# A change to a kernel

A Trainium2 kernel in raw Bass. Each change is traced through the code before it is run; then its result is given, and at the end why.

## The inputs

From the reference program:

~~~python
D_MODEL = 1024
BATCH = 1
SEQ = 256
DEPTH = 2
MEM_LEN = 256
POOL_WIDTH = D_MODEL // 2
POOL_GROUPS = 4
POOL_WINDOWS = (2, 4, 8, 16)
POOL_GROUP_IN = POOL_WIDTH // POOL_GROUPS
POOL_GROUP_OUT = D_MODEL // POOL_GROUPS
CONV_WIDTH = D_MODEL // 2
CONV_KERNEL = 31
IN_COLS = POOL_WIDTH + 2 * CONV_WIDTH + 2 * D_MODEL
N_XHEADS = 4
XHEAD_DIM = D_MODEL // N_XHEADS
D_FF = 2816
N_EXPERTS = 8
TOP_K = 2
N_DENSE = (DEPTH + 1) // 2
N_MOE = DEPTH // 2
EPS = 1e-6
kernel_name = "hybrid_pool_conformer_xattn_moe_trunk"
_drawn_inputs = setup_inputs
def setup_inputs(seed: int = 0) -> dict:
    key = jax.random.key(seed)
    ks = iter(jax.random.split(key, 32))
    f32 = jnp.float32
    def w(shape, fan_in):
        return jax.random.normal(next(ks), shape, f32) * (fan_in ** -0.5)
    def gain(shape):
        return 1.0 + 0.01 * jax.random.normal(next(ks), shape, f32)
    def bias(shape):
        return 0.01 * jax.random.normal(next(ks), shape, f32)
    return {
        "x": jax.random.normal(next(ks), (BATCH, SEQ, D_MODEL), f32),
        "mem": jax.random.normal(next(ks), (BATCH, MEM_LEN, D_MODEL), f32),
        "g_mix": gain((DEPTH, D_MODEL)),
        "w_in": w((DEPTH, D_MODEL, IN_COLS), D_MODEL),
        "w_pool": w((DEPTH, POOL_GROUPS, POOL_GROUP_IN, POOL_GROUP_OUT), POOL_GROUP_IN),
        "pool_scale": 1.0 + 0.02 * jax.random.normal(next(ks), (DEPTH, D_MODEL), f32),
        "w_dw": w((DEPTH, CONV_KERNEL, 1, CONV_WIDTH), CONV_KERNEL),
        "b_dw": bias((DEPTH, CONV_WIDTH)),
        "conv_ln_g": gain((DEPTH, CONV_WIDTH)),
        "conv_ln_b": bias((DEPTH, CONV_WIDTH)),
        "w_conv_out": w((DEPTH, CONV_WIDTH, D_MODEL), CONV_WIDTH),
        "w_mix_out": w((DEPTH, D_MODEL, D_MODEL), D_MODEL),
        "g_xattn": gain((DEPTH, D_MODEL)),
        "g_mem": gain((DEPTH, D_MODEL)),
        "w_xq": w((DEPTH, D_MODEL, D_MODEL), D_MODEL),
        "w_xkv": w((DEPTH, D_MODEL, 2 * D_MODEL), D_MODEL),
        "w_xo": w((DEPTH, D_MODEL, D_MODEL), D_MODEL),
        "g_ffn": gain((DEPTH, D_MODEL)),
        "w_ffn_gu": w((N_DENSE, D_MODEL, 2 * D_FF), D_MODEL),
        "w_ffn_down": w((N_DENSE, D_FF, D_MODEL), D_FF),
        "w_router": w((N_MOE, D_MODEL, N_EXPERTS), D_MODEL),
        "b_router": bias((N_MOE, N_EXPERTS)),
        "w_moe_gu": w((N_MOE, N_EXPERTS, D_MODEL, 2 * D_FF), D_MODEL),
        "w_moe_down": w((N_MOE, N_EXPERTS, D_FF, D_MODEL), D_FF),
        "g_final": gain((D_MODEL,)),
    }
def setup_inputs(seed=0):
    import zlib
    import numpy as np
    out = dict(_drawn_inputs(seed))
    spreads = {}
    factors = {'g_mix': 3.067,
     'conv_ln_g': 6.317,
     'conv_ln_b': 4.026,
     'g_xattn': 8.0,
     'g_mem': 8.0,
     'g_final': 185.002,
     'g_ffn': 8.0,
     'b_router': 64.0}
    for name, (base, spread) in spreads.items():
        noise = np.random.default_rng([zlib.crc32(name.encode()), seed]).standard_normal(out[name].shape)
        drawn = base * np.exp(spread * noise) if base else spread * noise
        out[name] = jnp.asarray(drawn.astype(out[name].dtype))
    for name, factor in factors.items():
        out[name] = (out[name] * factor).astype(out[name].dtype)
    return out
~~~

## The kernel

This version passes the check below. Parts that the changes do not touch are left out, as marked.

~~~python
import math
from contextlib import ExitStack
import concourse.bass as bass
from concourse import mybir
F32 = mybir.dt.float32
F32R = mybir.dt.float32r
I32 = mybir.dt.int32
ALU = mybir.AluOpType
ACT = mybir.ActivationFunctionType
X_AXIS = mybir.AxisListType.X
P = 128
EPS = 1e-6
UNIT = 2048
RING_A = 4
RING_M = 11
# ... lines 16 to 19 left out
LIGHT = (1, 3, 5, 7)
LOOP_FROM = 6
SEGS = ((0, 512), (512, 512), (1024, 384))
class BankPlan:
    def __init__(self):
        self.used = [0] * 8
        self.of = {}
        self.before = {}
        self.last = [None] * 8
    def add(self, label, bank):
# ... lines 30 to 32 left out
        self.before[label], self.last[bank] = self.last[bank], label
# ... lines 34 to 68 left out
def trunk(nc, x, mem, g_mix, w_in, w_pool, pool_scale, w_dw, b_dw, conv_ln_g, conv_ln_b, w_conv_out,
          w_mix_out, g_xattn, g_mem, w_xq, w_xkv, w_xo, g_ffn, w_ffn_gu, w_ffn_down, w_router,
          b_router, w_moe_gu, w_moe_down, g_final, out):
    DEPTH, D = g_mix.shape
    S = x.shape[1]
    KC = D // P
# ... lines 75 to 77 left out
    TAPS = w_dw.shape[1]
# ... lines 79 to 83 left out
    FF = w_ffn_down.shape[1]
    FB = 256
    NB = FF // FB
    NE = w_moe_gu.shape[1]
    VROWS = 4 * DEPTH * KC + DEPTH * KC + 3 * DEPTH * CC
    assert (D, S, CW, DEPTH, NE) == (1024, 256, 512, 2, 8) and NB * FB == FF and VROWS <= P
    units = stream_plan(DEPTH, NB)
    NA = len(units)
    index = {u: n for n, u in enumerate(units)}
    MW = [1024, 1024, 512, 256]
    MB = len(MW)
    assert sum(MW) == FF
# ... lines 96 to 98 left out
    piece = {bh: n for n, bh in enumerate(PIECES)}
    before_block = [sum(c < b for c, h in PIECES) for b in range(MB)]
    moe = expert_units(MW)
    NM = len(moe)
    NS = len(SEGS)
    assert NM % RING_M == 0 and NM % HL == 0
# ... lines 105 to 109 left out
    def plan_norm(kind, L, at=(4, 5, 6, 7), pieces=range(4)):
        for b in pieces:
            plan.add(("norm", norm_id(kind, L), b), at[b])
# ... lines 113 to 186 left out
    ROWS_BANK = (6, 1)
    SC_BANK = (0, 5, 2, 6)
    LIGHT_ROWS = (1, 4)
    LIGHT_G, LIGHT_U = (0, 5, 2), (1, 6, 7)
# ... lines 191 to 209 left out
    with ExitStack() as ctx:
# ... lines 211 to 214 left out
        bank = [ctx.enter_context(nc.psum_tensor(f"bank{b}", [P, 512], F32)) for b in range(8)]
# ... lines 216 to 225 left out
        QKV = RING_A * UNIT
        _, qTh, _, kTl, vl, arena = share(
            [("below", [P, QKV], F32), ("qTh", [P, 8, S], F32R), ("between", [P, 8, S], F32), ("kTl", [P, 8, S], F32R),
             ("vl", [P, NT, D], F32R)],
            [("arena", [P, RING_M * UNIT], F32)])
        raw = [arena[:, s * UNIT:(s + 1) * UNIT] for s in range(RING_M)]
        at = RING_A * UNIT
        def carve(n):
            nonlocal at
            at += n
            assert at <= RING_M * UNIT
            return arena[:, at - n:at]
# ... lines 238 to 258 left out
        WH = sb("WH", [P, HL, UNIT], F32R)
        WL = sb("WL", [P, HL, UNIT], F32R)
# ... lines 261 to 349 left out
        raw_landed = [sem(f"raw_landed{s}") for s in range(RING_M)]
        hi_ready, lo_ready, unit_used = sem("hi_ready"), sem("lo_ready"), sem("unit_used")
# ... lines 352 to 364 left out
            "pool_step", "pooled_hi", "pooled_lo", "zpool_ready", "conv_step"))
        cen_ready, csq_ready, csum, cstd, crstd, cnorm, csilu, s_hi, s_lo = (sem(n) for n in (
            "conv_centred", "conv_squared", "conv_chunks_summed", "conv_std", "conv_rstd", "conv_normed",
            "conv_silu", "s_hi", "s_lo"))
        pool_tail, gate_scaled = sem("pool_tail"), sem("gate_scaled")
        zc_ready, z_ready, z_hi, z_lo, x_add, kT_ready, v_ready, qT_ready = (sem(n) for n in (
            "zc_ready", "z_ready", "z_hi", "z_lo", "x_add", "kT_ready", "v_ready", "qT_ready"))
        k_hi, k_lo, v_hi, v_lo, q_hi, p_hi = (sem(n) for n in ("k_hi", "k_lo", "v_hi", "v_lo", "q_hi", "p_hi"))
        mx_ready, nmx_ready, p_exp, rden, p_norm, pT_ready, o_hi, o_lo = (sem(n) for n in (
            "mx_ready", "nmx_ready", "p_exp", "rden", "p_norm", "pT_ready", "o_hi", "o_lo"))
        silu_done, h_ready, hT_hi, hT_lo = (sem(n) for n in ("silu_done", "h_ready", "hT_hi", "hT_lo"))
        tab_ready, wrg_ready, xT_early, xT_late, route, ex_ready, sel_ready = (sem(n) for n in (
            "table_ready", "wrg_ready", "xT_early", "xT_late", "route", "ex_ready", "sel_ready"))
        zero_ready, rq_ready, tri_ready, top_ready, x_gained = (sem(n) for n in (
            "zero_ready", "rq_ready", "tri_ready", "top_ready", "x_gained"))
        zeros_set, xrows_zero, dispatch, xrows_out, xg_in, gate_pair = (sem(n) for n in (
            "zeros_set", "xrows_zeroed", "dispatch", "rows_dispatched", "rows_loaded",
            "gate_pair"))
        y_out, y_stored, early_go, early_in, early_add = (sem(n) for n in (
            "y_evicted", "y_stored", "early_go", "early_in", "early_added"))
        nit_ready, PM_ready, PM0_ready, PT_ready, g_hi, g_lo, out_ready, stored = (
            sem(n) for n in ("nit_ready", "PM_ready", "PM0_ready", "PT_ready", "gather_hi",
                             "gather_lo", "out_ready", "stored"))
        first_half, hi_half, lo_half, gmix_in, first_hi, first_lo = (sem(n) for n in (
            "first_half", "hi_half", "lo_half", "gmix_in", "first_hi", "first_lo"))
        gained, out_scaled = sem("gained"), sem("out_scaled")
        order_ready, first_rows, scatter_done = (sem(n) for n in ("order_ready", "first_rows", "scatter_done"))
        light_used, light_gu, light_y, light_silu, light_h, light_T, light_hT = (sem(n) for n in (
# ... lines 393 to 399 stand in the diff
        POOL_STEPS = 2 + 3 * CC
        def full(label):
            b, k = plan.of[label]
            return bank_full[b], k
        def upto(turn, each, first):
            return turn * each + first
        def heavy(turn, each, first):
            if isinstance(turn, int) and turn <= LOOP_FROM:
                return (turn + 1) // 2 * each + first
            return turn * each + (first - LOOP_FROM // 2 * each)
        def stored_before(turn):
            if isinstance(turn, int) and turn <= LOOP_FROM:
                return 16 * (turn + turn // 2 + 1)
            return turn * 16 + 16 * (LOOP_FROM // 2 + 1)
        def mfull(label, turn):
            b, k = per.of[label]
            return bank_full[b], heavy(turn, per.used[b], base[b] + k)
        def bk(label):
            return bank[plan.of[label][0]]
        def mbk(label):
            return bank[per.of[label][0]]
        def last_result(kind, L, j):
            if kind in ("a", "b", "pin", "gate", "k", "q"):
                return (kind, L, j)
            if kind == "wpool":
                return (kind, L, 3)
            if kind == "cout":
                return (kind, L, 2 * j + 1)
            if kind in ("mix", "xo", "v") and j % 2:
                return (kind, L, j // 2, NT - 1)
            if kind == "gu" and j % 2:
                return (kind, L, j // 2, NT - 1)
            if kind == "down" and j == NB - 1:
                return ("ffn", L, 1, NT - 1)
            return None
        n_used, used_at = 0, []
        for u in units:
            n_used += last_result(*u) is None
            used_at.append(n_used)
        used_base, n_used, moe_used = n_used, 0, []
        def moe_result(i):
            kind, b, q = moe[i]
            if kind in ("g", "u") and q == 3:
                return (kind, b, 1)
            if kind == "gu" and q == MW[b] // 128 - 1:
                return ("u", b, 0) if MW[b] == 512 else ("g", b, 0)
            return ("y", 1) if (kind, b) == ("down", MB - 1) else None
        for i in range(NM):
            n_used += moe_result(i) is None
            moe_used.append(n_used)
        used_per = n_used
        def through(n):
            label = last_result(*units[n])
            return full(label) if label else (unit_used, used_at[n])
        def mthrough(i, turn):
            off, label = i // NM, moe_result(i % NM)
            if label:
                b, k = per.of[label]
# ... lines 458 to 467 stand in the diff
        views = ((pu, 0), (s1, 0), (s2, 1), (s1, 0), (s2, 1))
        part = early_h[:, 0:512].rearrange("p (c s) -> p c s", c=2)
        XN = {("mix", 0): 0, ("mem", 0): 1, ("mix", 1): 2, ("ffn", 1): 3}
        def xadd(L, stage, i):
            return 12 * L + {"mix": 0, "xo": 4, "ffn": 8}[stage] + i + 1
        def read(label):
            kind, *r = label
            if kind in ("vec", "vec2"):
                return vec_ready, 1 if kind == "vec" else 4
            if kind == "chunk1":
                return ht_lo, 4 * norm_id("mix", r[0]) + 1
            if kind == "norm":
                N, b = r
                return (ht_hi if N == norm_id("mem", 0) else ht_lo), 4 * N + b + 1
            if kind == "xT":
                return (xT_early, r[0] + 1) if r[0] < 2 else (xT_late, r[0] - 1)
            if kind in ("logits", "rank", "count", "gather"):
                return {"logits": (sel_ready, 2),
                        "rank": (route, ROUTE_RANK), "count": (route, ROUTE_COUNT),
                        "gather": (g_lo, r[0] + 1 if r else 0)}[kind]
            L = r[0]
            if kind in ("mix", "xo", "ffn"):
                return x_add, xadd(L, kind, 2 * r[1] + r[2] if kind != "ffn" else 2 * r[2] + r[1])
            return {
                "a": lambda j: (cu_ready, 2 * L + j + 1),
                "b": lambda j: (sig_b, 2 * L + j + 1),
                "pin": lambda j: (pu_ready, 2 * L + j + 1),
                "gate": lambda j: (gate_ready, 8 * L + j + 1),
# ... lines 496 to 508 left out
        def mread(label, back, turn):
            kind, *r = label
            s, n, k = {
# ... lines 512 to 515 left out
                "rowsT": lambda b: (g_lo, 2, 4 + b + 1),
            }[kind](*r)
            return s, (upto if kind in ("y", "rowsT") else heavy)(turn, n, k - n * back)
# ... lines 519 to 521 left out
                return w_in[L].rearrange("(k p) n -> p k n", p=P)[:, :, c0:c0 + 256]
            if kind in ("k", "q"):
                w = w_xkv if kind == "k" else w_xq
                return w[L].rearrange("(k p) n -> p k n", p=P)[:, :, j * 256:j * 256 + 256]
            if kind == "wpool":
                return w_pool[L].rearrange("g p n -> p g n")
            if kind == "cout":
                return w_conv_out[L].rearrange("(k p) n -> p k n", p=P)[:, :, j * 512:j * 512 + 512]
            if kind in ("mix", "xo", "v"):
                w = {"mix": w_mix_out, "xo": w_xo, "v": w_xkv}[kind]
                c0 = (D if kind == "v" else 0) + (j // 2) * 512
                return w[L].rearrange("(k p) n -> p k n", p=P)[:, 4 * (j % 2):4 * (j % 2) + 4, c0:c0 + 512]
            if kind == "gu":
                return gu_src(w_ffn_gu[L // 2], j)
            return w_ffn_down[L // 2].rearrange("(b k p) n -> b p k n", k=2, p=P)[j]
        def gu_src(w, j):
            v = w.rearrange("(k p) (s f) -> p k s f", p=P, s=2)
            return v[:, 4 * (j % 2):4 * (j % 2) + 4, :, (j // 2) * FB:(j // 2) * FB + FB]
        def wdst(kind, slot):
            r = raw[slot]
            if kind in ("a", "b", "pin", "gate", "k", "q"):
                return r.rearrange("p (k n) -> p k n", k=8)
            if kind == "wpool":
                return r[:, 0:1024].rearrange("p (g n) -> p g n", g=4)
            if kind == "gu":
                return r.rearrange("p (k s f) -> p k s f", k=4, s=2)
            if kind == "down":
                return r.rearrange("p (k n) -> p k n", k=2)
# ... lines 550 to 555 stand in the diff
            at = LIGHT_ROWS if isinstance(turn, int) and turn in LIGHT else ROWS_BANK
            return bank[at[b]][:, :].rearrange("p (c s) -> p c s", c=4)
        def width(n):
            return 1024 if n < NA and units[n][0] == "wpool" else UNIT
        block = ctx.enter_context(nc.Block())
        @block.sync
        def _(sp):
            sp.dma_start(xs[:, 0, :], x[0].rearrange("(t p) d -> p t d", p=P)[:, 0]).then_inc(x_in[0], 16)
            sp.dma_start(rows[0:DEPTH * KC, 0, :], g_mix.rearrange("l (k p) -> (l k) p", p=P)).then_inc(gmix_in, 16)
            sp.dma_start(wdst("a", 0)[:, 0:4], wsrc(*units[0])[:, 0:4]).then_inc(first_half, 16)
            sp.dma_start(wdst("a", 0)[:, 4:8], wsrc(*units[0])[:, 4:8]).then_inc(raw_landed[0], 16)
            sp.dma_start(wdst("b", 1), wsrc(*units[1])).then_inc(raw_landed[1], 16)
            r = DEPTH * KC
            for src in (g_xattn, g_mem, g_ffn, pool_scale, b_dw, conv_ln_g, conv_ln_b):
                v = src.rearrange("l (k p) -> (l k) p", p=P)
                sp.dma_start(rows[r:r + v.shape[0], 0, :], v).then_inc(rows_in, 16)
                r += v.shape[0]
            sp.dma_start(rows[0:TAPS * CC, 1:1 + DEPTH, :],
                         w_dw.rearrange("l k o (c p) -> (k o c) l p", p=P)).then_inc(rows_in, 16)
            sp.dma_start(brow[:, :], b_router).then_inc(rows_in, 16)
            for n, (kind, L, j) in list(enumerate(units))[2:]:
                if n == 3:
                    sp.dma_start(mem_in, mem[0].rearrange("(t p) d -> p t d", p=P)).then_inc(mem_in_s, 16)
                if n >= RING_A:
                    sp.wait_ge(lo_ready, n - RING_A + 1)
                dst, src = wdst(kind, n % RING_A), wsrc(kind, L, j)
                if kind == "gu":
                    for s in range(2):
                        sp.dma_start(dst[:, :, s, :], src[:, :, s, :]).then_inc(raw_landed[n % RING_A], 16)
                else:
                    sp.dma_start(dst, src).then_inc(raw_landed[n % RING_A], 16)
            def load_expert_unit(e, i):
                kind, b, q = moe[i]
                s = i % RING_M
                if kind == "down":
                    if b < MB - 1:
                        w = w_moe_down[0].rearrange("e (b p k) n -> e b p (k n)", k=2, p=P)
                        src = w[bass.ds(e, 1), F0[b] // 256 + q].rearrange("o p n -> (o p) n")
                        sp.dma_start(raw[s], src).then_inc(raw_landed[s], 16)
                    else:
                        w = w_moe_down[0].rearrange("e (b k p) n -> e b p k n", k=2, p=P)
                        src = w[bass.ds(e, 1), F0[b] // 256 + q].rearrange("o p k n -> (o p) k n")
                        sp.dma_start(wdst("down", s), src).then_inc(raw_landed[s], 16)
                    return
                w = w_moe_gu[0].rearrange("e (k p) (s f) -> e p k s f", p=P, s=2)
                f0, fw = F0[b], MW[b]
                if kind == "gu":
                    ks = KC * 128 // fw
                    dst = raw[s].rearrange("p (k s f) -> p k s f", s=2, f=fw)
                    for h in range(2):
                        src = w[bass.ds(e, 1), :, ks * q:ks * q + ks, h, f0:f0 + fw].rearrange("o p k f -> (o p) k f")
                        sp.dma_start(dst[:, :, h, :], src).then_inc(raw_landed[s], 16)
                else:
# ... lines 609 to 618 stand in the diff
                    w = w_moe_down[0].rearrange("e (h f) n -> e f h n", h=2)
                    src = w[bass.ds(e, 1), half - P:half].rearrange("o p h n -> (o p) h n")
                    sp.dma_start(wdst("down", u), src).then_inc(light_landed[LIGHT_DOWN[u]], 16)
                    return
                f0 = u // 5 * half + u % 5 * 256
                src = w_moe_down[0][bass.ds(e, 1), f0:f0 + 256].rearrange("o (p k) n -> (o p) (k n)", k=2)
# ... lines 625 to 641 stand in the diff
                if i < RING_A:
                    sp.wait_ge(lo_ready, last_dense[i] + 1)
                elif i == RING_A:
                    sp.wait_ge(s_lo, CC * DEPTH)
                    sp.wait_ge(o_lo, 4 * DEPTH)
                load_expert_unit(0, i)
            def slot_free(i, turn):
                if i < RING_M:
                    i, turn = i + NM, turn - 1
                i -= RING_M
                if isinstance(turn, int) and turn in LIGHT:
                    sp.wait_ge(*light_through(2, i - NM + RING_M, LIGHT.index(turn)))
                else:
                    sp.wait_ge(lo_ready, heavy(turn, NM, NA + i + 1))
            def load_rows(e, turn, count=P):
                sp.wait_ge(g_lo, upto(turn, 2, 4))
                sp.dma_start(xg[0:count], xblock[bass.ds(e, 1), 0:count].rearrange("o p d -> (o p) d")
                             ).then_inc(xg_in, 16)
            def rows_of(turn):
                return HALF if turn in LIGHT else P
            def expert_at(i):
                return sp.value_load(order[0:1, i:i + 1], min_val=1, max_val=NE - 1)
            for i in range(RING_M, NM):
                sp.wait_ge(lo_ready, NA + i - RING_M + 1)
                load_expert_unit(0, i)
            sp.wait_ge(order_ready, 1)
            for turn in range(1, LOOP_FROM):
                e = expert_at(turn + 1)
# ... lines 670 to 672 left out
                for i in range(NM):
# ... lines 674 to 679 left out
            with sp.Fori(LOOP_FROM, n) as it:
                e = sp.value_load(order[0:1, bass.ds(it - LOOP_FROM, 1)], min_val=0, max_val=NE - 1)
                for i in range(NM):
                    if i < RING_M:
                        sp.wait_ge(*light_through(2, i, LIGHT.index(LOOP_FROM - 1)))
                        sp.wait_ge(lo_ready, heavy(it, NM, max(NA + i - RING_M + 1, LOOP_FROM // 2 * NM)))
                    else:
                        slot_free(i, it)
                    load_expert_unit(e, i)
                    if i == 22:
                        load_rows(it + 1, it)
            load_light_turn(expert_at(NE), n, LIGHT.index(NE - 1), True)
            sp.dma_start(fin_gain, g_final.rearrange("(o k p) -> o k p", o=1, p=P).to_broadcast([P, KC, P])
                         ).then_inc(gfin_in, 16)
            for r in range(1, 4):
                m, t = divmod(r, 2)
                sp.wait_ge(out_ready, r)
                sp.dma_start(out[0].rearrange("(t p) d -> p t d", p=P)[:, t, m * 512:m * 512 + 512],
                             xn[:, t, m * 512:m * 512 + 512]).then_inc(stored, 16)
            sp.wait_ge(stored, 4 * 16)
        LANDS = {"gu": 32}
        landed = [0] * RING_M
        dense_landed = []
        for n, (kind, L, j) in enumerate(units):
            landed[n % RING_A] += LANDS.get(kind, 16)
            dense_landed.append(landed[n % RING_A])
        landed_base = list(landed)
        moe_landed, per_slot = [], [0] * RING_M
        for i, (kind, b, q) in enumerate(moe):
            per_slot[i % RING_M] += LANDS.get(kind, 16)
            moe_landed.append(per_slot[i % RING_M])
# ... lines 711 to 721 stand in the diff
            g.memset(ident[:, :], 0.0).then_inc(c_id0, 1)
            g.memset(upper, 1.0).then_inc(c_id0, 1)
            g.memset(ones, 1.0).then_inc(c_one, 1)
            pool.wait_ge(c_id0, 2)
            g.affine_select(out=ident[:, :], in_=ident[:, :], compare_op=ALU.not_equal, fill=1.0, base=0,
                            pattern=[[-1, P]], channel_multiplier=1).then_inc(c_id, 1)
            g.affine_select(out=upper, in_=upper, compare_op=ALU.is_ge, fill=0.0, base=0,
                            pattern=[[1, P]], channel_multiplier=-1).then_inc(c_id, 1)
            g.iota(iota[:, :], pattern=[[1, P]], base=1, channel_multiplier=0,
                   allow_small_or_imprecise_dtypes=True).then_inc(c_iota, 1)
            g.iota(m16[:, :, :], pattern=[[0, CC], [1, PPAD]], base=1, channel_multiplier=0,
                   allow_small_or_imprecise_dtypes=True).then_inc(c_cnt0, 1)
            g.memset(cu[:, :, 0:PAD], 0.0).then_inc(c_pad, 1)
            g.memset(pu[:, :, 0:PPAD], 0.0).then_inc(c_pad, 1)
            pool.wait_ge(c_cnt0, 1)
            for c, w in enumerate(WINDOWS):
                g.tensor_scalar(m16[:, c, :], m16[:, c, :], float(w), None, ALU.min).then_inc(c_cnt0, 1)
            g.memset(zeros, 0.0).then_inc(zeros_set, 1)
            g.memset(mhalf[:, :], -0.5).then_inc(c_half, 1)
            g.memset(eps[:, :], EPS).then_inc(c_eps, 1)
            g.memset(tri[:, :, :], 1.0).then_inc(tri_ready, 1)
            pool.wait_ge(tri_ready, 1)
            g.affine_select(out=tri[:, :, :], in_=tri[:, :, :], compare_op=ALU.is_gt, fill=0.0, base=0,
                            pattern=[[-1, NE], [1, NE]], channel_multiplier=0).then_inc(tri_ready, 1)
            pool.wait_ge(c_half, 1)
            def rstd(N):
                pool.wait_ge(var_ready, N + 1)
                g.tensor_tensor(rs[:, N, :], vv[:, N, :], mhalf[:, :], ALU.pow).then_inc(rstd_ready, 1)
            rstd(norm_id("mix", 0))
            rstd(norm_id("mem", 0))
            for L in range(DEPTH):
# ... lines 753 to 757 left out
                for i in range(CC):
                    lag = 1 << i
                    (src, s0), (dst, d0) = views[i], views[i + 1]
                    pool.wait_ge(pool_step, o + 2 + i)
                    g.tensor_tensor(dst[:, i - d0:CC - d0, PPAD:PPAD + S], src[:, i - s0:CC - s0, PPAD:PPAD + S],
                                    src[:, i - s0:CC - s0, PPAD - lag:PPAD + S - lag],
# ... lines 764 to 824 left out
            for c, pick in enumerate((F1, F2)):
# ... lines 826 to 830 left out
            for j in range(2 * NT):
                g.indirect_dma_start(xrows[:, :], bass.IndirectOffsetOnAxis(dest[:, j:j + 1], 0), xn[:, j % NT, :],
                                     None).then_inc(xrows_out, 16)
            pool.wait_ge(xrows_out, 2 * NT * 16)
            pool.wait_ge(g_lo, 4)
# ... lines 836 to 858 left out
            pool.wait_ge(g_lo, upto(turn, 2, 4))
            pool.sem_inc(early_go, 1)
            pool.wait_ge(xrows_out, 2 * NT * 16)
            for j in range(2 * NT):
                pool.wait_ge(early_go, 1)
                g.indirect_dma_start(early[j], None, xrows[:, :], bass.IndirectOffsetOnAxis(origin[:, j:j + 1], 0)
# ... lines 865 to 867 left out
        def _(act):
            a = nc.scalar
            def hi(n):
                if n >= NA:
                    i = n - NA
                    act.wait_ge(raw_landed[i % RING_M], landed_base[i % RING_M] + moe_landed[i])
# ... lines 874 to 877 left out
                s = raw[n % RING_A] if n < NA else raw[(n - NA) % RING_M]
                a.activation(WH[:, n % HL, 0:width(n)], s[:, 0:width(n)], ACT.Copy).then_inc(hi_ready, 1)
            def squares(N, src, pieces, ready):
                for i, (m, t) in enumerate(pieces):
                    act.wait_ge(*ready(i, t))
                    ms = slice(m * 512, m * 512 + 512)
                    a.activation(xn[:, t, ms], src[:, t, ms], ACT.Square, scale=D ** -0.5,
# ... lines 885 to 906 left out
            def x_squares(kind, L, stage, m):
                squares(norm_id(kind, L), xs, BY_HALF[2 * m:2 * m + 2],
                        lambda i, t: (x_add, xadd(L, stage, 2 * m + i)))
# ... lines 910 to 952 left out
            for n, (kind, L, j) in enumerate(units):
                if n < NA - 1 and (kind, j) not in (("cout", 1), ("v", 2), ("v", 3)):
# ... lines 955 to 1053 left out
                if (kind, L, j) == ("xo", 1, 3):
                    squares(norm_id("ffn", 1), xs, BY_HALF[2:3], lambda i, t: (x_add, xadd(1, "xo", 2)))
                    hi(NA + 1)
# ... lines 1057 to 1084 left out
                if (kind, L, j) == ("xo", 1, 3):
# ... lines 1086 to 1090 left out
                    hi(NA + 2)
# ... lines 1092 to 1120 left out
            def gather_hi(banks, at_full):
                for b in banks:
# ... lines 1123 to 1134 left out
            def rows_hi(b, turn, rows_full, whole, half):
                act.wait_ge(*rows_full)
                if half:
# ... lines 1138 to 1141 left out
                    if not whole:
                        ins.then_inc(g_lo, 1)
                if whole:
                    a.activation(XH[:, 4 * b:4 * b + 4, 0:P], rows_T(b, turn), ACT.Copy).then_inc(g_hi, 1)
            def light_scalar(turn, nth, last=False):
                for j in range(NS):
                    act.wait_ge(light_gu, nth * 2 * NS + j + 1)
                    a.activation(light_sg(j), bank[LIGHT_G[j]][:, 0:SEGS[j][1]], ACT.Silu).then_inc(light_silu, 1)
                for j, (o, w) in enumerate(SEGS):
                    act.wait_ge(light_T, nth * NS + j + 1)
                    a.activation(hTf[:, o:o + w], bank[LIGHT_G[j]][:, 0:w], ACT.Copy).then_inc(light_hT, 1)
                if last:
# ... lines 1154 to 1156 left out
                else:
                    for b in range(2):
                        rows_hi(b, turn, (light_rows, 2 * nth + b + 1), True, False)
                act.wait_ge(y_stored, stored_before(turn))
                act.wait_ge(light_y, nth + 1)
                a.activation(ysb[:, 0:512], bank[3][:, :], ACT.Copy).then_inc(y_out, 2)
                if last:
                    return
                act.wait_ge(y_out, upto(turn, 2, 4))
# ... lines 1166 to 1168 left out
            def turn_scalar(turn, next_rows):
                def hi_m(i):
                    s = i % RING_M
                    act.wait_ge(*heavy_landed(i, turn))
                    act.wait_ge(*mthrough(i - HL, turn))
                    a.activation(WH[:, (NA + i) % HL, :], raw[s], ACT.Copy).then_inc(hi_ready, 1)
                def silu(b, h):
                    act.wait_ge(*mfull(("g", b, h), turn))
                    act.wait_ge(h_ready, heavy(turn, MP, 2 * NB + before_block[b]))
# ... lines 1178 to 1185 left out
                if not (isinstance(turn, int) and turn == 0):
                    for i in range(HL):
                        hi_m(i)
                for i, (kind, b, q) in enumerate(moe):
                    if i and i + 2 < NM:
# ... lines 1191 to 1203 left out
                    if (kind, b) == ("down", MB - 1):
# ... lines 1205 to 1209 left out
                        act.wait_ge(y_out, upto(turn, 2, 4))
                        if isinstance(turn, int) and turn == 0:
                            act.wait_ge(xrows_out, 2 * NT * 16)
                        act.dma_start(xblock[bass.ds(turn, 1)].rearrange("o p d -> (o p) d"), ysb[:, :]
                                      ).then_inc(y_stored, 16)
            for turn in range(LOOP_FROM):
# ... lines 1216 to 1221 left out
            with act.Fori(LOOP_FROM, n) as it:
                act.wait_ge(tab_ready, it - (LOOP_FROM - 1))
# ... lines 1224 to 1235 left out
        def _(dve):
# ... lines 1237 to 1239 left out
            def lo(n):
                dve.wait_ge(hi_ready, n + 1)
                s = raw[n % RING_A] if n < NA else raw[(n - NA) % RING_M]
                w = width(n)
                v.tensor_tensor(WL[:, n % HL, 0:w], s[:, 0:w], WH[:, n % HL, 0:w].bitcast(F32),
                                ALU.subtract).then_inc(lo_ready, 1)
            def lo_expert(i, half):
                if half == 0:
                    dve.wait_ge(hi_ready, NA + i + 1)
                hs = slice(half * 1024, half * 1024 + 1024)
                return v.tensor_tensor(WL[:, (NA + i) % HL, hs], raw[i][:, hs],
                                       WH[:, (NA + i) % HL, hs].bitcast(F32), ALU.subtract)
# ... lines 1252 to 1255 left out
            def norm_scale(N, src):
                norm_var(N)
                dve.wait_ge(rstd_ready, N + 1)
                for t in range(NT):
                    v.tensor_scalar(xn[:, t], src[:, t], rs[:, N, t:t + 1], None, ALU.mult).then_inc(xn_ready, 1)
# ... lines 1261 to 1281 left out
            def conv_taps(L, count):
                for _ in range(count):
# ... lines 1284 to 1286 left out
                    half, i = divmod(i, 2 * TAPS)
                    k, c = divmod(i, 2)
                    c += 2 * half
                    if k == 0:
                        if c % 2 == 0:
                            dve.wait_ge(cu_ready, 2 * L + half + 1)
# ... lines 1293 to 1299 left out
            def sum_chunks(src, done_so_far):
                v.tensor_tensor(part, src[:, 0:2, :], src[:, 2:4, :], ALU.add).then_inc(csum, 1)
# ... lines 1302 to 1342 left out
            def add_x(L, stage, kind, halves, tiles=range(NT)):
# ... lines 1344 to 1363 left out
            for b in range(4):
                mix_lo(0, b)
                if b == 1:
                    dve.wait_ge(hi_ready, 1)
                    v.tensor_tensor(WL[:, 0, 1024:2048], raw[0][:, 1024:2048], WH[:, 0, 1024:2048].bitcast(F32),
                                    ALU.subtract).then_inc(lo_ready, 1)
            lo(1)
            for n, (kind, L, j) in enumerate(units):
# ... lines 1372 to 1374 left out
                if n < NA - 1 and (kind, j) not in (("cout", 0), ("cout", 1), ("q", 0), ("v", 0), ("v", 2), ("v", 3)):
# ... lines 1376 to 1427 left out
                if (kind, j) == ("v", 2):
# ... lines 1429 to 1441 left out
                    for i, (w, w0) in enumerate(((s1, 0), (s2, 1))):
# ... lines 1443 to 1623 left out
            def gather_lo(banks, want):
                for b in banks:
# ... lines 1626 to 1630 left out
                    ins.then_inc(g_lo, 1)
# ... lines 1632 to 1636 left out
            lo_expert(1, 1).then_inc(lo_ready, 1)
            gather_lo((3,), lambda b: b + 1)
            lo(NA + 2)
# ... lines 1640 to 1664 left out
            def rows_lo(b, turn, whole, half):
                if not whole:
                    return
                dve.wait_ge(g_hi, upto(turn, 2, 4 + b + 1))
                v.tensor_tensor(XL[:, 4 * b:4 * b + 4, 0:P], rows_T(b, turn),
                                XH[:, 4 * b:4 * b + 4, 0:P].bitcast(F32), ALU.subtract).then_inc(g_lo, 1)
# ... lines 1671 to 1680 left out
            def light_vector(turn, nth, last=False):
                if last:
# ... lines 1683 to 1690 left out
                for j, (o, w) in enumerate(SEGS):
                    dve.wait_ge(light_silu, nth * NS + j + 1)
                    dve.wait_ge(light_gu, nth * 2 * NS + NS + j + 1)
                    v.tensor_tensor(light_sg(j), light_sg(j), bank[LIGHT_U[j]][:, 0:w], ALU.mult).then_inc(light_h, 1)
                if not last:
                    for b in range(2):
                        rows_lo(b, turn, True, False)
            def turn_vector(turn, next_rows):
                def lo_m(i):
                    dve.wait_ge(hi_ready, heavy(turn, NM, NA + i + 1))
                    v.tensor_tensor(WL[:, (NA + i) % HL, :], raw[i % RING_M],
                                    WH[:, (NA + i) % HL, :].bitcast(F32), ALU.subtract).then_inc(lo_ready, 1)
                def hT_lo_m(b):
                    for h in range(max(1, MW[b] // 512)):
                        hs = slice(h * 512, h * 512 + min(MW[b], 512))
                        dve.wait_ge(hT_hi, heavy(turn, MP, NB + 1 + piece[b, h] + 1))
                        v.tensor_tensor(hTlm[:, hs], mbk(("hT", b, h))[:, 0:min(MW[b], 512)], hThm[:, hs].bitcast(F32),
                                        ALU.subtract).then_inc(hT_lo, 1)
                def gated(b, h, label, up):
                    hs = slice(h * 512, h * 512 + min(MW[b], 512))
                    dve.wait_ge(silu_done, heavy(turn, MP, 2 * NB + piece[b, h] + 1))
                    dve.wait_ge(*mfull(label, turn))
                    v.tensor_tensor(hhm[:, hs], sgm[:, hs], up, ALU.mult).then_inc(h_ready, 1)
                if not (isinstance(turn, int) and turn == 0):
                    for i in range(HL):
                        lo_m(i)
                for i, (kind, b, q) in enumerate(moe):
                    if i and i + 2 < NM:
                        lo_m(i + 2)
                    if isinstance(turn, int) and turn == 0 and i < 4:
# ... lines 1721 to 1736 left out
            for turn in range(LOOP_FROM):
# ... lines 1738 to 1743 left out
            with dve.Fori(LOOP_FROM, n) as it:
# ... lines 1745 to 1767 left out
        def _(pe):
# ... lines 1769 to 1779 left out
            def split(n):
                pe.wait_ge(lo_ready, n + 1)
                return WH[:, n % HL, :], WL[:, n % HL, :]
            def to_feature_major(kind, L, src, ready, pieces=range(4)):
                for b in pieces:
                    label = ("norm", norm_id(kind, L), b)
                    ps = claim(label)
                    for c in range(2):
                        for t in range(NT):
                            pe.wait_ge(*ready(t))
                            k = 2 * b + c
                            ins = te.transpose(ps[:, c * S + t * P:c * S + t * P + P],
                                               src[:, t, k * P:k * P + P], ident[:, :])
# ... lines 1793 to 1804 left out
            def x_T(kind, L, stage, m):
                N, pieces = norm_id(kind, L), (2 * m, 2 * m + 1)
                ps = {b: claim(("norm", N, b)) for b in pieces}
                for t in range(NT):
                    pe.wait_ge(x_add, xadd(L, stage, 2 * m + t))
# ... lines 1810 to 1864 left out
            def first_unit(n, L):
# ... lines 1866 to 1868 left out
                for k in range(KC):
                    if k % 4 == 0:
                        pe.wait_ge(*((lo_half, 1) if k + n == 0 else (lo_ready, n + 1)))
# ... lines 1872 to 1979 left out
            def late_xT(i, t, chunks):
                ps = claim(("xT", i))
                for c, kk in enumerate(chunks):
# ... lines 1983 to 2008 left out
            for n, (kind, L, j) in enumerate(units):
# ... lines 2010 to 2176 left out
                    pe.wait_ge(PM0_ready, t + 1)
                    for c in range(2):
                        kk = 2 * b + c
                        ins = te.matmul(ps[:, c * 2 * P:c * 2 * P + P], xs[:, t, kk * P:kk * P + P], PM[:, t, :],
                                        start=(t, c) == (0, 0), stop=(t, c) == (NT - 1, 1), skip_group_check=True)
                done(ins, ("gather", b))
            for b in range(4):
                gather(b)
            def claim_m(label, turn):
                prev = per.before[label]
                back = prev is None
                prev = prev or per.last[per.of[label][0]]
                if not (back and prev[0] == "rowsT"):
                    pe.wait_ge(*mread(prev, back, turn))
                return mbk(label)
            def done_m(ins, label):
                ins.then_inc(bank_full[per.of[label][0]], 1)
            def rows_m(b, turn, ps):
                if isinstance(turn, int) and turn == 0:
                    pe.wait_ge(first_rows, 16)
                else:
                    pe.wait_ge(xg_in, upto(turn, 16, 0))
                for c in range(4):
                    ins = te.transpose(ps[:, c * P:c * P + P], xg[:, (4 * b + c) * P:(4 * b + c) * P + P],
                                       ident[:, :])
                return ins
            def light_tensor(turn, nth, last=False):
                def both(outs, lefts, rights, start, stop):
# ... lines 2205 to 2223 stand in the diff
                        f = c // 2 * 2 * P
                        cols = light_sg(j)[:, f + c % 2:f + 2 * P:2] if 4 * j + c < 10 else light_sg(j)[:, f:f + P]
                        ins = te.transpose(bank[LIGHT_G[j]][:, c * P:c * P + P], cols, ident[:, :])
                    ins.then_inc(light_T, 1)
                pe.wait_ge(y_out, upto(turn, 2, 2))
                for u in range(11):
                    if u in (0, 2, 4):
                        pe.wait_ge(light_hT, nth * NS + u // 2 + 1)
                    pe.wait_ge(*down_in(u, nth))
                    w = raw[u]
                    for k in range(2):
                        o = (2 * (u % 5) + k) * P + u // 5 * HALF if u < 10 else 10 * P + k * HALF
                        ins = both(bank[3], hTf[:, o:o + HALF],
                                   (w[:, k * 1024:k * 1024 + 512], w[:, k * 1024 + 512:k * 1024 + 1024]),
                                   (u, k) == (0, 0), (u, k) == (10, 1))
                    ins.then_inc(light_y if u == 10 else light_used, 1)
                    if u in (5, 7) and not last:
                        b = u // 2 - 2
                        rows_m(b, turn, bank[LIGHT_ROWS[b]]).then_inc(light_rows, 1)
                    if u == 7 and last:
                        pe.wait_ge(PM_ready, 1)
                        for t in range(NT):
                            ins = te.transpose(bank[LIGHT_ROWS[0]][:, t * P:t * P + P], PM[:, t, :], ident[:, :])
                        ins.then_inc(PT_turned, 1)
            def turn_tensor(turn, first=False):
                def hT_m(b):
                    for h in range(max(1, MW[b] // 512)):
                        pe.wait_ge(h_ready, heavy(turn, MP, 2 * NB + piece[b, h] + 1))
# ... lines 2252 to 2257 left out
                for i, (kind, b, q) in enumerate(moe):
                    if first and i < 4:
                        pe.wait_ge(g_lo, i + 1)
                    if first and i == 4:
                        for bb in (0, 5, 2, 3):
                            pe.wait_ge(*read(plan.last[bb]))
                    if not first and i == 0:
                        pe.wait_ge(g_lo, upto(turn, 2, 3))
                    if not first and i == 2:
                        pe.wait_ge(g_lo, upto(turn, 2, 4))
                    if kind == "down" and q % 2 == 0:
                        pe.wait_ge(hT_lo, heavy(turn, MP, NB + 1 + piece[b, q // 2] + 1))
                    pe.wait_ge(lo_ready, heavy(turn, NM, NA + i + 1))
                    wh, wl = WH[:, (NA + i) % HL, :], WL[:, (NA + i) % HL, :]
# ... lines 2272 to 2329 left out
            for turn in range(1, LOOP_FROM):
# ... lines 2331 to 2336 left out
            with pe.Fori(LOOP_FROM, n) as it:
# ... lines 2338 to 2340 left out
            pe.wait_ge(y_out, upto(n, 2, 4))
# ... lines 2342 to 2346 left out
_INS = ["x", "mem", "g_mix", "w_in", "w_pool", "pool_scale", "w_dw", "b_dw", "conv_ln_g", "conv_ln_b",
        "w_conv_out", "w_mix_out", "g_xattn", "g_mem", "w_xq", "w_xkv", "w_xo", "g_ffn", "w_ffn_gu",
        "w_ffn_down", "w_router", "b_router", "w_moe_gu", "w_moe_down", "g_final"]
# ... lines 2350 to 2363 left out
~~~

## The check

Each version is built for the chip and then run in the instruction-level simulator with its race detector on. The run must end, and the outputs must be finite and agree with the reference within bounds. A version can fail by a data race, a semaphore race, a deadlock, NaN or inf, wrong values, a read of memory that it has not written, or a refusal by the build. The simulator fills memory that was never written with NaN and refuses most reads of bytes that still belong to an earlier tile.

## Change 1, to the kernel above

~~~diff
--- before.py
+++ after.py
@@ -393,7 +393,7 @@
             "light_part_used", "light_gu_done", "light_y_done", "light_silu_done", "light_h_ready",
             "light_hT_turned", "light_hT_ready"))
         light_landed = [sem(f"light_landed{s}") for s in range(RING_M)]
-        LIGHT_DOWN = (0, 1, 2, 8, 3, 4, 5, 9, 6, 7, 10)
+        LIGHT_DOWN = (0, 4, 1, 5, 6, 2, 7, 8, 3, 9, 10)
         light_rows, PT_turned = sem("light_rows_turned"), sem("PT_turned")
         ROUTE_RANK, ROUTE_DIFF, ROUTE_COUNT, ROUTE_PICK, ROUTE_SORT = 9, 12, 13, 14, 24
         DISPATCH_STEPS = 41
@@ -458,10 +458,9 @@
                 return bank_full[b], heavy(turn, per.used[b], off * per.used[b] + base[b] + k)
             return unit_used, heavy(turn, used_per, off * used_per + used_base + moe_used[i % NM])
         def light_through(stage, k, nth):
-            last = k == (10 if stage == 2 else KC - 1)
-            if last:
-                return (light_y, nth + 1) if stage == 2 else (light_gu, nth * 2 * NS + stage * NS + NS)
-            return light_used, nth * 24 + 7 * stage + k + 1
+            if stage == 2:
+                return (light_y, nth + 1) if k == 10 else (light_used, nth * 17 + 7 + k + 1)
+            return (light_gu, nth * 2 * NS + 2 * NS) if k == KC - 1 else (light_used, nth * 17 + k + 1)
         xn_b = xn[:, :, :].rearrange("p t d -> p (t d)")
         s1 = xn_b[:, 0:W1].rearrange("p (c s) -> p c s", c=CC)
         s2 = xn_b[:, W1:W1 + W2].rearrange("p (c s) -> p c s", c=CC - 1)
@@ -550,6 +549,8 @@
             return r.rearrange("p (k n) -> p k n", k=4)
         def gathered(b):
             return bank[GATHER_BANK[b]][:, :].rearrange("p (c s) -> p c s", c=2)[:, :, 0:P]
+        def light_row(r):
+            return arena[:, r % 4 * 2 * FF:r % 4 * 2 * FF + 2 * FF]
         def light_sg(j):
             return (sgm[:, 0:512], sgm[:, 512:1024], hhm[:, 0:384])[j]
         def rows_T(b, turn):
@@ -609,10 +610,10 @@
                     h = 0 if kind == "g" else 1
                     src = w[bass.ds(e, 1), :, 2 * q:2 * q + 2, h, f0:f0 + fw].rearrange("o p k f -> (o p) k f")
                     sp.dma_start(raw[s].rearrange("p (k f) -> p k f", k=2), src).then_inc(raw_landed[s], 16)
-            def load_light_row(e, stage, r):
-                w = w_moe_gu[0].rearrange("e (k p) (s f) -> e k s p f", p=P, s=2)
-                src = w[bass.ds(e, 1), r, stage].rearrange("o p f -> (o p) f")
-                sp.dma_start(arena[:, r * FF:r * FF + FF], src).then_inc(light_landed[r], 16)
+            def load_light_row(e, r):
+                w = w_moe_gu[0].rearrange("e (k p) n -> e k p n", p=P)
+                src = w[bass.ds(e, 1), r].rearrange("o p n -> (o p) n")
+                sp.dma_start(light_row(r), src).then_inc(light_landed[r % 4], 16)
             def load_light_down(e, u):
                 half = FF // 2
                 if u == 10:
@@ -625,17 +626,17 @@
                 sp.dma_start(raw[u], src).then_inc(light_landed[LIGHT_DOWN[u]], 16)
             def load_light_turn(e, turn, nth, last=False):
                 for r in range(KC):
-                    u = (r * FF + FF - 1) // UNIT
-                    sp.wait_ge(lo_ready, heavy(turn, NM, max(NA - RING_M + u + 1, 0 if isinstance(turn, int) else
-                                                             LOOP_FROM // 2 * NM)))
-                    load_light_row(e, 0, r)
-                for r in range(KC):
-                    sp.wait_ge(*light_through(0, r, nth))
-                    load_light_row(e, 1, r)
-                    if r == 4 and not last:
+                    if r < 4:
+                        u = ((r + 1) * 2 * FF - 1) // UNIT
+                        sp.wait_ge(lo_ready, heavy(turn, NM, max(NA - RING_M + u + 1, 0 if isinstance(turn, int) else
+                                                                 LOOP_FROM // 2 * NM)))
+                    else:
+                        sp.wait_ge(*light_through(0, r - 4, nth))
+                    load_light_row(e, r)
+                    if r == 5 and not last:
                         load_rows(turn + 1, turn, rows_of(turn + 1))
                 for u in range(11):
-                    sp.wait_ge(*light_through(1, (u * UNIT + UNIT - 1) // FF, nth))
+                    sp.wait_ge(*light_through(0, 4 + (u * UNIT + UNIT - 1) // (2 * FF), nth))
                     load_light_down(e, u)
             last_dense = {i: max(n for n in range(NA) if n % RING_A == i) for i in range(RING_A)}
             for i in (0, 3, 1, 4, 5, 2, *range(6, RING_M)):
@@ -711,11 +712,11 @@
         def heavy_landed(i, turn):
             s = i % RING_M
             return raw_landed[s], heavy(turn, per_slot[s], landed_base[s] + moe_landed[i])
-        def row_in(stage, r, nth):
-            return light_landed[r], (48 * nth + 16 * stage) + 16
+        def row_in(r, nth):
+            return light_landed[r % 4], (48 * nth + r // 4 * 16) + 16
         def down_in(u, nth):
             s = LIGHT_DOWN[u]
-            return light_landed[s], 48 * nth + 48 if s < KC else 16 * nth + 16
+            return light_landed[s], 48 * nth + 48 if s < 4 else 16 * nth + 16
         @block.gpsimd
         def _(pool):
             g = nc.gpsimd
@@ -2205,19 +2206,19 @@
                     for r in range(2):
                         ins = te.matmul(outs[r * HALF:r * HALF + HALF], lefts, rights[r], start=start, stop=stop)
                     return ins
-                for stage, banks in enumerate((LIGHT_G, LIGHT_U)):
-                    for r in range(KC):
-                        if stage == 0 and r in (0, 4):
-                            pe.wait_ge(g_lo, upto(turn, 2, 3 + r // 4))
-                        pe.wait_ge(*row_in(stage, r, nth))
+                for r in range(KC):
+                    if r in (0, 4):
+                        pe.wait_ge(g_lo, upto(turn, 2, 3 + r // 4))
+                    pe.wait_ge(*row_in(r, nth))
+                    for half, banks in enumerate((LIGHT_G, LIGHT_U)):
+                        w_row = light_row(r)[:, half * FF:half * FF + FF]
                         for j, (o, w) in enumerate(SEGS):
-                            at = r * FF + o
                             ins = both(bank[banks[j]][:, 0:w], XF[:, r, P:P + HALF],
-                                       (arena[:, at:at + w], arena[:, at + FF // 2:at + FF // 2 + w]), r == 0, r == KC - 1)
+                                       (w_row[:, o:o + w], w_row[:, FF // 2 + o:FF // 2 + o + w]), r == 0, r == KC - 1)
                             if r == KC - 1:
                                 ins.then_inc(light_gu, 1)
-                        if r < KC - 1:
-                            ins.then_inc(light_used, 1)
+                    if r < KC - 1:
+                        ins.then_inc(light_used, 1)
                 for j, (o, w) in enumerate(SEGS):
                     pe.wait_ge(light_h, nth * NS + j + 1)
                     for c in range(w // P):
~~~

### Trace

1. Hunks in order.
 - `LIGHT_DOWN` gets a new permutation, so down loads 1 to 9 each move to another `light_landed` semaphore.
 - `light_through` counts 17 `light_used` per light turn, where it counted 24. All gate and up rows fall under one stage.
 - `light_row(r)` is new. It gives `arena` columns in four slots of `2 * FF` = 5632.
 - `load_light_row(e, r)` loads gate and up of one row chunk in one DMA and signals `light_landed[r % 4]`.
 - `load_light_turn` loads rows 0-3 against `lo_ready` and rows 4-7 against `light_through(0, r - 4, nth)`. `load_rows` moves to r == 5. The down loads wait on rows 4-7.
 - `row_in` and `down_in` get new thresholds.
 - `light_tensor` runs r outside and half inside, so banks `LIGHT_G` = (0, 5, 2) and `LIGHT_U` = (1, 6, 7) accumulate together.

2. Space and source shape. Four slots of 5632 make 22528 columns. `RING_M * UNIT` is 11 * 2048 = 22528, so slot 3 ends exactly at the end of the arena. The source view `"e (k p) n -> e k p n"`, indexed `[ds(e,1), r]`, gives [1, 128, 5632], and `"o p n -> (o p) n"` gives [128, 5632]. This matches `light_row(r)`. A gate half at columns 0..2815 and an up half at 2816..5631 match `half * FF`. Inside a half, `FF // 2 + o` with o + w up to 1408 ends at 2816. Every slice stays inside the row.

3. Do rows 0-3 overwrite raw expert data too early? For r = 0, u = 5631 // 2048 = 2. For r = 1, 2, 3, u is 5, 8, 10. At turn 1, `heavy` adds 33, so the wait is NA + 22 + u + 1. That is the lo step of turn 0's units 22 to 32, the last users of slots 0 to 10. The lo step also waits for `hi_ready`, so both readers of the slot are done. This closes.

4. Do rows 4-7 overwrite rows 0-3 too early? Row 4 waits for `light_used >= nth*17 + 1`. The increment sits on the last matmul of row 0 after both halves. The Trainium skill's TensorE page says that matmuls complete in program order, so every read of row 0 is over. Row 7 waits for 17*nth + 4, row 3's increment. Rows 0-6 give 7 increments and u = 0..9 give 10, for a total of 17. The down threshold `nth*17 + 7 + k + 1` agrees, and its last unit remains on `light_y`.

5. Do the down loads overwrite rows? The index is 4 + (u*2048 + 2047) // 5632. It gives row 4 for u = 0, 1; row 5 for u = 2, 3, 4; row 6 for u = 5, 6, 7; and row 7 for u = 8, 9, 10. Row 7 uses `light_gu >= 6*nth + 6`, the last up matmul. Unit 2 spans slots 0 and 1, and row 5 being used implies row 4 used. The overwrite is ordered.

6. Can mixed increments meet one wait? Semaphores 0-3 each take row r, row r + 4, then a down unit: u = 0, 2, 5, 8. Row 4 is issued only after PE has waited for row 0 at 48*nth + 16. Unit 0 is issued after row 4 was used, hence landed at 48*nth + 32. Unit 2 on semaphore 1 follows row 5, unit 5 on semaphore 2 follows row 6, and unit 8 on semaphore 3 follows row 7. Each then reaches 48*nth + 48, as `down_in` expects. Semaphores 4-10 carry one load per light turn, 16*nth + 16. In the next light turn, row 0 comes only after an intervening heavy turn that reused the slots. No wait here is ambiguous.

7. Is there a cycle through `load_rows` at r == 5? It waits for `g_lo >= 2*turn + 4`, produced from rows already loaded in the preceding turn. PE has rows 0-5 without it, and the `g_lo` producers do not need row 6. No cycle shows. `xg` is overwritten only once both of its transposed halves were consumed.

8. Consumers of `light_gu`. At r = 7 half 0 gives increments 1, 2, 3 and half 1 gives 4, 5, 6. `light_scalar` waits for j + 1 and `light_vector` for `NS + j + 1`, so both still name the right banks. ScalarE reading bank 0 while PE finishes banks 1, 6, 7 touches different banks. Each bank holds one group whose pieces are `both`'s two partition halves, in different quadrants if `HALF` is 64 as its column slices imply; its definition is left out. `start` is set only at r == 0, so the interleaving clears no other group's bits.

9. The up banks are now first written at r == 0 rather than after all gate rows. Who holds 1, 6 and 7 then? `rows_T` at a heavy turn uses `ROWS_BANK = (6, 1)`: the next turn's rows with b = 0 stand in bank 6, those with b = 1 in bank 1. ScalarE reads them in `rows_hi` and, in the half form that feeds `XF`, increments `g_lo` once per b.

10. Numbers for turn 1, after heavy turn 0. Gather gives `g_lo` 1..4, rows b = 0 gives 5 and rows b = 1 gives 6, in line with `"rowsT": (g_lo, 2, 4 + b + 1)`. At r = 0 PE executes `pe.wait_ge(g_lo, upto(turn, 2, 3 + r // 4))`, which is `g_lo >= 5`. That closes bank 6. Then `row_in(0, 0)` waits for light_landed[0] >= 16. With half = 1, j = 0, PE writes `bank[1]` with start true. The wait for 6 comes only at r = 4. In the old order stage 1 wrote bank 1 after stage 0's r = 4 had already waited for 6; that protection was lost with the loop swap.

11. Does another wait imply 6? The row 0 DMA waits only for `lo_ready` at unit 24, and SP's `load_rows`, which does wait for `g_lo >= 6`, stands after row 5. `y_out` is waited for only before the down loop. The only other cover would be ScalarE's `rows_hi(1)` lying before something PE awaited late in the heavy turn, such as the last `hT_lo`. ScalarE's heavy-turn placement is in left-out lines 1191-1203, so that cannot be read here. In printed lines nothing orders ScalarE's read of bank 1 before PE's write at r = 0. Light turns 3, 5 and 7 repeat the same pattern after heavy turns 2, 4 and 6. The skill's PSUM page counts a PE write against a ScalarE read in one bank and quadrant as a collision.

12. Bank 7 is the remaining up bank. Its last heavy reader is in the left-out plan, so it stays undecided. Bank 1 again receives rows at u == 5 of the light turn, after the transposes waited for `light_h`, so the up data there was consumed.

13. Weighing: the DMA ring, counts and semaphores all close. The fault is the early write to bank 1 under a wait that covers only bank 6. It is met in the first light turn, and the detector would be expected to report PE's matmul against ScalarE's copy. What remains uncertain is whether an unseen placement in the heavy turn supplies the order. The forecast is a data race on PSUM bank 1.

Verdict before the run: it fails with a data race (chance of passing: 27 in 100).

### Result

The version failed with a data race.

~~~text
PsumBankConflict: PSUM bank conflict (core 0): PE WRITE(bank1) and the earlier Activation READ(bank1) both use PSUM bank 1, partitions 0-31, and nothing orders them: the earlier instruction is Activation instruction #429 and engine PE is only synchronized with Activation instructions through #427.
Prior Instruction I-2941 : ACT Activation out=[dt.float32@XF_set+1664:[[2048, 128], [256, 2], [1, 64]]] in=[dt.float32@bank1_set+256:[[512, 128], [128, 2], [1, 64]], 0, 1, 0] func=ActivationFunctionType.Copy  update:S[gather_lo]++1
Current Instruction I-10837 :  PE Matmult out=[dt.float32@bank1_set:[[512, 64], [1, 512]]] in=[dt.float32@arena_set+2816:[[22528, 128], [1, 512]], dt.float32@XF_set+128:[[2048, 128], [1, 64]]] start_tensor_calc=True stop_tensor_calc=False tile_size=(128, 64) tile_position=(0, 0) 
~~~

## Trying a fix

Step 10 found it: the matmult into `bank1`, reading arena column 2816, is row 0's up half under `g_lo >= 5`. Activation #429 fills `XF` chunks 6 and 7 and makes `gather_lo` 6. The repair must put the wait for 6 before the first write to bank 1.

~~~diff
--- before.py
+++ after.py
@@ -2208,6 +2208,6 @@
                     return ins
                 for r in range(KC):
-                    if r in (0, 4):
-                        pe.wait_ge(g_lo, upto(turn, 2, 3 + r // 4))
+                    if r == 0:
+                        pe.wait_ge(g_lo, upto(turn, 2, 4))
                     pe.wait_ge(*row_in(r, nth))
                     for half, banks in enumerate((LIGHT_G, LIGHT_U)):
~~~

At turn 1 the wait becomes `g_lo >= 6`, which covers both readers of `ROWS_BANK` and all of `XF`, so the later wait is redundant. ScalarE's half-form reads precede its waits on `light_gu`, as the old order also needed, so a deadlock is unlikely. The last reader of bank 7 is likely covered by the waits on `h_ready` and `hT_lo` in the heavy turn. Left-out lines remain the main risk. Chance of passing: 86 in 100.

The patched version passed the check.

The run confirms that asking for `g_lo >= 6` at r == 0 orders the read before the write; the patched version was not run on a chip. The patch cures the race but orders slightly more than needed: the gate matmuls of row 0 now also wait for the b = 1 copies. The gate matmuls of rows 1 to 3 stand behind the first write to bank 1 in PE's program order, so any cure that keeps the merged loop order makes them wait too. Keeping the wait for 5 at r == 0 and adding a wait for 6 just before its half 1 would free row 0's gate matmuls. The forecast's cover for bank 7 rests on the left-out plan and is a guess.

## Why change 1 failed

The deciding rule is on the Trainium skill's PSUM page: a PE write and a ScalarE read of one bank and quadrant need an order. Before the change, all eight gate rows, and with them the wait at r == 4, came before the first up matmul. On a chip (not run), an overlap would raise `PSUM_COLLISION` and give wrong reads, and a late copy would take sums of the up product for rows.

The trace in hindsight. Steps 9 to 11 decided it, and they hold.

Recounted: `light_used` 7 + 10 = 17; four slots of 5632 = 22528; `down_in` 48 on semaphores 0 to 3 for u = 0, 2, 5, 8; turn 1 waits 5 and 6.

Step 11 left open whether unseen lines 1191-1203 supplied an order; the message settles that they do not. Step 12 left bank 7 undecided because the plan is left out; the patched version still writes that bank at r == 0 and draws no report in the simulator. Step 8 inferred `HALF` as 64, and the message's 64-partition output confirms it.

To carry over. When two stages of matmuls are merged into one loop, list the PSUM banks that the second stage now writes on the first trip, and check that earlier uses of each bank by other engines are still ordered before that write.
